# A change to a kernel

A Trainium2 kernel in raw Bass. Each change is traced through the code before it is run; then its result is given, and at the end why.

## The inputs

From the reference program:

~~~python
D_MODEL = 1024
BATCH = 1
SEQ = 256
DEPTH = 1
EPS = 1e-6
ROPE_THETA = 10000.0
Q_BLOCK = 128
A_HEADS = 8
A_HEAD_DIM = 64
A_WIDTH = A_HEADS * A_HEAD_DIM
MOBA_BLOCK = 256
MOBA_TOPK = 3
B_HEADS = 8
B_NOPE = 64
B_ROPE = 32
B_QK = B_NOPE + B_ROPE
B_V = 64
B_Q_RANK = 384
B_KV_RANK = 256
B_WIDTH = B_HEADS * B_V
D_FF = 4 * D_MODEL
IN_SPLITS = (A_WIDTH, A_WIDTH, A_WIDTH, B_Q_RANK, B_KV_RANK, B_ROPE, D_MODEL, D_MODEL)
IN_WIDTH = sum(IN_SPLITS)
kernel_name = "hybrid_gated_moba_mla_block"
_drawn_inputs = setup_inputs
def setup_inputs(seed: int = 0) -> dict:
    key = jax.random.key(seed)
    ks = jax.random.split(key, 15)
    def dense(k, fan_in, shape):
        return jax.random.normal(k, shape, jnp.float32) * fan_in ** -0.5
    def gain(k, shape):
        return 1.0 + 0.02 * jax.random.normal(k, shape, jnp.float32)
    return {
        "x": jax.random.normal(ks[0], (BATCH, SEQ, D_MODEL), jnp.float32),
        "g_mix": gain(ks[1], (DEPTH, D_MODEL)),
        "w_in": dense(ks[2], D_MODEL, (DEPTH, D_MODEL, IN_WIDTH)),
        "b_gate": 0.02 * jax.random.normal(ks[3], (DEPTH, 2, D_MODEL), jnp.float32),
        "g_cq": gain(ks[4], (DEPTH, B_Q_RANK)),
        "w_q_up": dense(ks[5], B_Q_RANK, (DEPTH, B_Q_RANK, B_HEADS * B_QK)),
        "g_ckv": gain(ks[6], (DEPTH, B_KV_RANK)),
        "w_kv_up": dense(ks[7], B_KV_RANK, (DEPTH, B_KV_RANK, B_HEADS * (B_NOPE + B_V))),
        "w_o_a": dense(ks[8], A_WIDTH, (DEPTH, A_WIDTH, D_MODEL)),
        "w_o_b": dense(ks[9], B_WIDTH, (DEPTH, B_WIDTH, D_MODEL)),
        "w_out": dense(ks[10], D_MODEL, (DEPTH, D_MODEL, D_MODEL)),
        "g_mlp": gain(ks[11], (DEPTH, D_MODEL)),
        "w_ff1": dense(ks[12], D_MODEL, (DEPTH, D_MODEL, D_FF)),
        "w_ff2": dense(ks[13], D_FF, (DEPTH, D_FF, D_MODEL)),
        "g_final": gain(ks[14], (D_MODEL,)),
    }
def setup_inputs(seed=0):
    import zlib
    import numpy as np
    out = dict(_drawn_inputs(seed))
    spreads = {}
    factors = {'g_mix': 8.0, 'b_gate': 8.0, 'g_cq': 8.0, 'g_ckv': 8.0, 'g_mlp': 9.054, 'g_final': 8.278}
    for name, (base, spread) in spreads.items():
        noise = np.random.default_rng([zlib.crc32(name.encode()), seed]).standard_normal(out[name].shape)
        drawn = base * np.exp(spread * noise) if base else spread * noise
        out[name] = jnp.asarray(drawn.astype(out[name].dtype))
    for name, factor in factors.items():
        out[name] = (out[name] * factor).astype(out[name].dtype)
    return out
~~~

## The kernel

This version passes the check below. Parts that the changes do not touch are left out, as marked.

~~~python
from contextlib import ExitStack
import numpy as np
import concourse.bass as bass
from concourse import mybir
F32 = mybir.dt.float32
F32R = mybir.dt.float32r
BF16 = mybir.dt.bfloat16
ALU = mybir.AluOpType
ACT = mybir.ActivationFunctionType
AX_X = mybir.AxisListType.X
P = 128
SEQ, D = 256, 1024
TT = SEQ // P
KT = D // P
A_HEADS, A_DIM = 8, 64
A_WIDTH = A_HEADS * A_DIM
B_HEADS, B_NOPE, B_ROPE, B_V = 8, 64, 32, 64
B_QK = B_NOPE + B_ROPE
Q_RANK, KV_RANK = 384, 256
D_FF = 4 * D
EPS = 1e-6
ROPE_THETA = 10000.0
SCALE_A = float(A_DIM) ** -0.5
SCALE_B = float(B_QK) ** -0.5
MASKED = -3.0e38
ROOT_D = float(D) ** 0.5
QUART = 256
HALF = 512
COL_QA, COL_KA, COL_VA = 0, A_WIDTH, 2 * A_WIDTH
COL_CQ = 3 * A_WIDTH
COL_CKV = COL_CQ + Q_RANK
CKV_W = KV_RANK + B_ROPE
COL_GATE = COL_CKV + CKV_W
CQ, CKV, KA, QA, VA, QB0, QB1, KVB0, KVB1, GATE0 = range(10)
NGATE = 2 * D // HALF
CHUNKS = GATE0 + NGATE
SHAPE = {CQ: (Q_RANK, KT), CKV: (CKV_W, KT), KA: (HALF, KT), QA: (HALF, KT), VA: (HALF, KT),
         QB0: (4 * B_QK, 3), QB1: (4 * B_QK, 3), KVB0: (HALF, 2), KVB1: (HALF, 2)}
SHAPE.update({GATE0 + n: (HALF, KT) for n in range(NGATE)})
SLOTS = 4
SLOT_W = 2048
UNITS_OF = {}
_u = 0
for _c in range(CHUNKS):
    _n = 2 if SHAPE[_c][1] == KT else 1
    UNITS_OF[_c] = (_u, _n, SHAPE[_c][1] // _n)
    _u += _n
U_GATE = UNITS_OF[GATE0][0]
U_WO = _u
U_OUT = U_WO + 4
U_FF = U_OUT + 4
# ... lines 52 to 66 stand in the diff
QK_BANK = (7, 4, 5, 6)
Y_BANK = (2, 0, 2, 0)
WARM_UP = 36
ROW_BANK = (2, 3, 0, 1)
U_BANK = 4
S3, S1, S2, S4, A11, A12, A22, A21 = range(8)
LEFTS = 7 * P
B11, T1, B21, B22, T3, T2, T4 = range(7)
P1, P2, P3, P4, P5, P6, P7 = 5, 2, 1, 6, 0, 3, 7
PRODUCTS = ((P1, A11, B11), (P4, A22, T4), (P7, S3, T3), (P5, S1, T1), (P2, A12, B21), (P6, S2, T2), (P3, S4, B22))
FAST = FF_CHUNKS - 1
def rope_tables(dim):
    half = dim // 2
    inv = np.power(np.float32(ROPE_THETA), -np.arange(half, dtype=np.float32) / np.float32(half))
    ang = np.arange(SEQ, dtype=np.float32)[:, None] * inv.astype(np.float32)[None, :]
    cos, sin = np.cos(ang).astype(np.float32), np.sin(ang).astype(np.float32)
    c = np.concatenate([cos, cos], axis=1).reshape(TT, P, dim).transpose(1, 0, 2)
    s = np.concatenate([-sin, sin], axis=1).reshape(TT, P, dim).transpose(1, 0, 2)
    return np.ascontiguousarray(np.stack([c, s], axis=1))
def hybrid_block(nc, x, g_mix, w_in, b_gate, g_cq, w_q_up, g_ckv, w_kv_up, w_o_a, w_o_b, w_out,
                 g_mlp, w_ff1, w_ff2, g_final, rope_a, rope_b, out):
    x_v = x[0].rearrange("(t p) d -> p t d", p=P)
    out_v = out[0].rearrange("(t p) d -> p t d", p=P)
    w_in_v = w_in[0].rearrange("(k p) n -> p k n", p=P)
    w_q_v = w_q_up[0].rearrange("(k p) n -> p k n", p=P)
    w_kv_v = w_kv_up[0].rearrange("(k p) n -> p k n", p=P)
    w_o_v = [w_o_a[0].rearrange("(k p) n -> p k n", p=P), w_o_b[0].rearrange("(k p) n -> p k n", p=P)]
    w_out_v = w_out[0].rearrange("(k p) n -> p k n", p=P)
    w1_v = w_ff1[0].rearrange("(k p) n -> p k n", p=P)
    with ExitStack() as ctx:
        def sb(name, shape, dt):
            return ctx.enter_context(nc.sbuf_tensor(name, shape, dt))
        def sem(name):
            return ctx.enter_context(nc.semaphore(name))
# ... lines 101 to 110 left out
        prob = sb("prob", [P, 4, HALF], F32)
# ... lines 112 to 116 left out
        ident_h = sb("ident_h", [P, P], BF16)
        causal = sb("causal", [P, P], BF16)
# ... lines 119 to 123 left out
        negmax = sb("negmax", [P, NG, 4], F32)
        rowsum = sb("rowsum", [P, 4, 8], F32)
        rrow = sb("rrow", [P, 4, 8], F32)
# ... lines 127 to 135 left out
        ps = ctx.enter_context(nc.psum_tensor("ps", [P, 8, HALF], F32))
        N_MIX, N_CQ, N_CKV, N_MLP, N_FIN = 0, 2, 4, 6, 8
        R_QA, R_QB = 10, 12
# ... lines 139 to 143 left out
        oT_hi = lat_hi[:, :, :].rearrange("p (path k) s -> p path k s", path=2)
        oT_lo = lat_lo[:, :, :].rearrange("p (path k) s -> p path k s", path=2)
# ... lines 146 to 151 left out
        final_rows = qkT_b[:, 0, :, :].rearrange("p (t a) b -> p t (a b)", t=TT)
        x_landed = [sem(f"x_landed{t}") for t in range(TT)]
        gmix_landed = sem("gmix_landed")
        gcol_landed = sem("gcol_landed")
        tab_landed = sem("tab_landed")
        bias_landed = sem("bias_landed")
        grow_landed = sem("grow_landed")
        first_landed = sem("first_landed")
        raw_landed = [sem(f"raw_landed{s}") for s in range(SLOTS)]
        out_stored = sem("out_stored")
        zeroed = sem("zeroed")
        const_ready = sem("const_ready")
        whi_ready = sem("whi_ready")
        wlo_ready = sem("wlo_ready")
        chunk_half = sem("chunk_half")
        w2_used = sem("w2_used")
        x_turned = sem("x_turned")
        xT_hi_done = sem("xT_hi_done")
        xT_lo_done = sem("xT_lo_done")
        chunk_done = sem("chunk_done")
        act_read = sem("act_read")
        ssq_done = sem("ssq_done")
        var_done = sem("var_done")
        rstd_done = sem("rstd_done")
        lat_rows = sem("lat_rows")
        latT = sem("latT")
        latT_hi = sem("latT_hi")
        latT_lo = sem("latT_lo")
        rope_part = sem("rope_part")
        rows_dve = sem("rows_dve")
        rows_act = sem("rows_act")
        krope_done = sem("krope_done")
# ... lines 184 to 189 stand in the diff
        pT_ready = sem("pT_ready")
        pv_done = sem("pv_done")
        rrow_ready = sem("rrow_ready")
        p_scaled = sem("p_scaled")
        oT_hi_done = sem("oT_hi_done")
        oT_lo_done = sem("oT_lo_done")
        gate_lin = sem("gate_lin")
        gate_done = sem("gate_done")
        y_done = sem("y_done")
        m_part = sem("m_part")
        m_rows = sem("m_rows")
        m_turned = sem("m_turned")
        mT_hi = sem("mT_hi")
        mT_lo = sem("mT_lo")
        mix_done = sem("mix_done")
        res_done = sem("res_done")
        h_rows = sem("h_rows")
        h_turned = sem("h_turned")
        hT_hi = sem("hT_hi")
        hT_lo = sem("hT_lo")
        u_done = sem("u_done")
        u_act = sem("u_act")
        u_sq = sem("u_sq")
        u_turned = sem("u_turned")
        uT_hi_done = sem("uT_hi_done")
        uT_lo_done = sem("uT_lo_done")
        ff_done = sem("ff_done")
        w1_hi = sem("w1_hi")
        w1_lo = sem("w1_lo")
        w2_hi = sem("w2_hi")
        w2_lo = sem("w2_lo")
        last_hi = sem("last_hi")
# ... lines 222 to 251 left out
        def used(u):
            for c in range(CHUNKS):
                first, n, _ = UNITS_OF[c]
# ... lines 255 to 263 left out
        def bcast(ap, n):
            return ap.unsqueeze(1).broadcast_to([P, n, ap.shape[-1]])
        def unit_source(u):
            for c in range(CHUNKS):
                first, n, kts = UNITS_OF[c]
                if first <= u < first + n:
# ... lines 270 to 274 left out
                    col = {CQ: COL_CQ, CKV: COL_CKV, KA: COL_KA, QA: COL_QA, VA: COL_VA}.get(
                        c, COL_GATE + (c - GATE0) * HALF)
                    return w_in_v[:, k0:k0 + kts, col:col + w]
            if u < U_OUT:
                n, path = divmod(u - U_WO, 2)
                return w_o_v[path][:, :, n * HALF:(n + 1) * HALF]
# ... lines 281 to 289 left out
        def _(sp):
            def load_unit(u):
                s, src = u % SLOTS, unit_source(u)
                dst = raw[:, s, 0:unit_width(u)].rearrange("p (k n) -> p k n", k=src.shape[1])
                if u >= SLOTS:
                    sp.wait_ge(wlo_ready, 2 * (u - SLOTS) + 2)
                if u == 0:
                    half = src.shape[1] // 2
                    sp.dma_start(dst[:, 0:half, :], src[:, 0:half, :]).then_inc(first_landed, 16)
                    dst, src = dst[:, half:, :], src[:, half:, :]
                sp.dma_start(dst, src).then_inc(raw_landed[s], 16)
            def ff_slot(j):
                return raw[:, (U_FF + j) % SLOTS, :]
            def load_w1(c, p):
# ... lines 304 to 307 left out
                cols = c * HALF + p * 256
                sp.dma_start(ff_slot(p).rearrange("p (k n) -> p k n", k=KT),
                             w1_v[:, :, cols:cols + 256]).then_inc(raw_landed[(U_FF + p) % SLOTS], 16)
# ... lines 311 to 351 left out
        def _(pool):
            pool.memset(ident[:, :], 0.0).then_inc(zeroed, 1)
            pool.memset(ident_h[:, :], 0.0).then_inc(zeroed, 1)
            pool.memset(causal[:, :], 0.0).then_inc(zeroed, 1)
            pool.memset(neg_half[:, :], -0.5).then_inc(zeroed, 1)
            pool.wait_ge(zeroed, 4)
            for m in (ident, ident_h):
                pool.affine_select(out=m[:, :], in_=m[:, :], compare_op=ALU.not_equal, fill=1.0, base=0,
                                   pattern=[[-1, P]], channel_multiplier=1).then_inc(const_ready, 1)
            pool.affine_select(out=causal[:, :], in_=causal[:, :], compare_op=ALU.is_ge, fill=MASKED, base=0,
                               pattern=[[-1, P]], channel_multiplier=1).then_inc(const_ready, 1)
            with nc.allow_non_contiguous_dma(reason="columns of gains, a few KB"):
# ... lines 364 to 369 left out
            def inverse_root(src, dst, w, width, rest=EPS):
                pool.tensor_scalar(var[:, dst:dst + w], src, 1.0 / width, rest, ALU.mult,
                                   ALU.add).then_inc(var_done, 1)
                n_var[0] += 1
                pool.wait_ge(var_done, n_var[0])
                pool.tensor_tensor(rstd[:, dst:dst + w], var[:, dst:dst + w], neg_half[:, 0:w],
# ... lines 376 to 378 left out
            def scaled(src, dst, factor):
                pool.tensor_scalar(rstd[:, dst:dst + TT], rstd[:, src:src + TT], factor, None,
# ... lines 381 to 394 left out
            pool.wait_ge(scored, NG // 2)
            pool.dma_start(g_mlp_row, g_mlp[0].partition_broadcast(P)).then_inc(grow_landed, 16)
            pool.dma_start(g_fin_row, g_final.partition_broadcast(P)).then_inc(grow_landed, 16)
            def sum_blocks(c, p):
# ... lines 399 to 401 left out
                pool.dma_start(raw[:, s, HALF:2 * HALF], rows_of[:, 0, 0:HALF], accum_op=ALU.add)\
                    .then_inc(t1_summed[p], 16)
                pool.wait_ge(t3_landed[p], 16 * c)
                pool.dma_start(t3_raw[:, p, :], rows_of[:, 1, HALF:D], accum_op=ALU.add)\
                    .then_inc(t3_summed[p], 16)
            for t in range(TT):
                first = ssq[:, SSQ_MLP + 2 * t:SSQ_MLP + 2 * t + 1]
                pool.wait_ge(ssq_done, 6 + 2 * t + 1)
                pool.tensor_scalar(var[:, 10:11], first, 1.0 / D, EPS, ALU.mult, ALU.add).then_inc(var_done, 1)
# ... lines 411 to 431 left out
        def _(act):
            def copy(dst, src, scale=1.0):
                return nc.scalar.activation(dst, src, ACT.Copy, scale=scale)
# ... lines 435 to 446 left out
            def squares(src, n, col, junk):
                nc.scalar.activation(junk, src, ACT.Square, accum_out=ssq[:, col:col + 1]).then_inc(ssq_done, 1)
# ... lines 449 to 451 left out
            def qkT_copy(e):
                act.wait_ge(qk_turned, e + 1)
                bank = QK_BANK[e % 4]
                src = ps[:, bank, :].rearrange("p (b s) -> p b s", b=4)
                if e < 4:
                    which, t = 1 - e // 2, e % 2
                    copy(qkT_a[:, which, :, t * P:(t + 1) * P], src).then_inc(qkT_ready, 1)
                else:
                    which, c, t = (e - 4) // 4, (e - 4) % 4 // 2, e % 2
                    copy(qkT_b[0:B_QK, which, 4 * c:4 * c + 4, t * P:(t + 1) * P],
                         src[0:B_QK, :, :]).then_inc(qkT_ready, 1)
            def up_rows(c, t):
                src = chunk(c, t).rearrange("p (h n) -> p h n", h=4)
                slot = 2 * ((c - QB0) % 2) + t
                dst = rows[:, slot, 0:4 * B_QK].rearrange("p (h n) -> p h n", h=4)
                if c >= KVB0:
# ... lines 468 to 471 left out
                    copy(v_b[:, t, h * B_V:(h + 4) * B_V].rearrange("p (h n) -> p h n", h=4),
                         src[:, :, B_NOPE:B_NOPE + B_V], r)
# ... lines 474 to 477 left out
                copy(dst[:, :, 0:B_NOPE], src[:, :, 0:B_NOPE], r).then_inc(rows_act, 1)
# ... lines 479 to 481 left out
            with nc.allow_non_contiguous_dma(reason="a column of gains, 4 KB"):
                act.dma_start(gcol[:, 0:KT], g_mix[0].rearrange("(k p) -> p k", p=P)).then_inc(gmix_landed, 16)
            act.wait_ge(zeroed, 4)
            nc.scalar.activation(rrow[:, 0, 0:TT], neg_half[:, :], ACT.Exp)
# ... lines 486 to 505 left out
            for t in range(TT):
                squares(cq_rows[:, t, :], Q_RANK, N_CQ + t, prob[:, 2 + t, 0:Q_RANK])
# ... lines 508 to 512 left out
            act.wait_ge(lat_rows, 4)
            for t in range(TT):
                squares(ckv_rows[:, t, :], KV_RANK, N_CKV + t, prob[:, 2 + t, 0:KV_RANK])
            high_unit(7)
            act.wait_ge(gcol_landed, 32)
            for k in range(5):
                if k % 2 == 0:
                    act.wait_ge(latT, k // 2 + 1)
                copy(lat_hi[:, k, :], ps[:, 4 + k // 2, (k % 2) * SEQ:(k % 2 + 1) * SEQ],
                     gcol[:, KT + k:KT + k + 1]).then_inc(latT_hi, 1)
            high_unit(8)
            high_unit(9)
            high_unit(10)
            qkT_copy(0)
            qkT_copy(1)
            high_unit(11)
            high_unit(12)
            qkT_copy(2)
            qkT_copy(3)
            for t in range(TT):
                copy(v_a[:, t, :], chunk(VA, t), rstd[:, N_MIX + t:N_MIX + t + 1]).then_inc(act_read, 1)
            high_unit(13)
            up_both(QB0)
            high_unit(14)
            up_both(QB1)
            high_unit(15)
            qkT_copy(4)
            qkT_copy(5)
            up_both(KVB0)
            high_unit(16)
            qkT_copy(6)
            qkT_copy(7)
# ... lines 545 to 557 stand in the diff
            def tanh_rows(q):
                for t in range(TT):
                    act.wait_ge(gate_lin, TT * q + t + 1)
                    nc.scalar.activation(gates[:, t, q * HALF:(q + 1) * HALF],
                                         gates[:, t, q * HALF:(q + 1) * HALF], ACT.Tanh,
                                         scale=0.5).then_inc(gate_done, 1)
            def oT_high(j):
                path, t = divmod(j, 2)
                act.wait_ge(pv_done, O_GROUP[j] + 1)
                copy(oT_hi[:, path, :, t * P:(t + 1) * P],
                     ps[:, O_BANK, :].rearrange("p (b s) -> p b s", b=4)).then_inc(oT_hi_done, 1)
            def pT_copy(g):
                act.wait_ge(p_turned, g + 1)
                if g >= 2:
                    act.wait_ge(pv_done, g - 1)
                copy(prob[:, 2 + g % 2, :], ps[:, T_BANK[g % 2], :]).then_inc(pT_ready, 1)
            up_both(KVB1)
            qkT_copy(8)
            qkT_copy(9)
            high(U_GATE + AHEAD, 0)
            qkT_copy(10)
            qkT_copy(11)
            high(U_GATE + AHEAD, 1)
            for pair in range(PAIRS):
                if 2 * pair - 1 in O_GROUP:
                    oT_high(O_GROUP.index(2 * pair - 1))
                exps(2 * pair)
                exps(2 * pair + 1)
                high(U_GATE + AHEAD + 1 + pair, 0)
                pT_copy(2 * pair)
                pT_copy(2 * pair + 1)
                high(U_GATE + AHEAD + 1 + pair, 1)
                if pair in (2, 4):
                    tanh_rows(pair // 2 - 1)
            oT_high(3)
            tanh_rows(NGATE - 2)
            high_unit(U_GATE + AHEAD + 1 + PAIRS)
# ... lines 595 to 608 left out
            def res_squares(i, done, col):
                act.wait_ge(done, i + 1)
                t, n = divmod(i, 2)
                squares(xs[:, t, n * HALF:(n + 1) * HALF], HALF, col + i, prob[:, i, :])
# ... lines 613 to 625 left out
            def relu(c, p):
                act.wait_ge(u_done, c * 2 + p + 1)
                nc.scalar.activation(prob[:, p, :], ps[:, 4 + p, :], ACT.Relu).then_inc(u_act, 1)
# ... lines 629 to 654 left out
            def relu_square(c, p):
                act.wait_ge(u_done, c * 2 + p + 1)
                nc.scalar.activation(prob[:, p, :], ps[:, U_BANK, :], ACT.Relu).then_inc(u_act, 1)
                act.wait_ge(u_act, c * 2 + p + 1)
                nc.scalar.activation(rows[:, 2 * p + 1, :], prob[:, p, :], ACT.Square).then_inc(u_sq, 1)
# ... lines 660 to 713 left out
            def final_act(t, n):
# ... lines 715 to 719 left out
                cols = slice(n * HALF, (n + 1) * HALF)
                copy(final_rows[:, t, cols], final_rows[:, t, cols],
# ... lines 722 to 730 left out
            squares(xs[:, 1, HALF:HALF + QUART], QUART, SSQ_FIN + 3, prob[:, 3, 0:QUART])
# ... lines 732 to 736 left out
        def _(dve):
# ... lines 738 to 750 left out
            def rotate(src, dst, tab, t, r, heads, dim, tmp_a, tmp_b, done, before):
# ... lines 752 to 754 left out
                shape = dict(h=heads)
                a = tmp_a.rearrange("p (h n) -> p h n", **shape)
                b = tmp_b.rearrange("p (h n) -> p h n", **shape)
                cos, sin = bcast(tab[:, 0, t, :], heads), bcast(tab[:, 1, t, :], heads)
                nc.vector.scalar_tensor_tensor(out=a, in0=src, scalar=r, in1=cos, op0=ALU.mult, op1=ALU.mult)
                nc.vector.scalar_tensor_tensor(out=b[:, :, 0:half], in0=src[:, :, half:dim], scalar=r,
                                               in1=sin[:, :, 0:half], op0=ALU.mult, op1=ALU.mult)
                nc.vector.scalar_tensor_tensor(out=b[:, :, half:dim], in0=src[:, :, 0:half], scalar=r,
# ... lines 763 to 766 left out
                nc.vector.tensor_tensor(dst, a, b, ALU.add).then_inc(done, 1)
            def rotate_a(c):
                for t in range(TT):
                    src = chunk(c, t).rearrange("p (h n) -> p h n", h=A_HEADS)
                    col = (N_MIX if c == KA else R_QA) + t
                    slot = 2 * (c - KA) + t
                    rotate(src, rows[:, slot, :].rearrange("p (h n) -> p h n", h=A_HEADS), tab_a, t,
                           rstd[:, col:col + 1], A_HEADS, A_DIM, prob[:, 0, :],
                           prob[:, 1, :], rows_dve, slot)
            def rotate_qb(c):
                for t in range(TT):
                    src = chunk(c, t).rearrange("p (h n) -> p h n", h=4)[:, :, B_NOPE:B_QK]
                    slot = 2 * (c - QB0) + t
                    dve.wait_ge(rows_act, slot + 1)
                    dst = rows[:, slot, 0:4 * B_QK].rearrange("p (h n) -> p h n", h=4)[:, :, B_NOPE:B_QK]
                    rotate(src, dst, tab_b, t, rstd[:, R_QB + t:R_QB + t + 1], 4, B_ROPE,
                           prob[:, 0, 0:4 * B_ROPE], prob[:, 1, 0:4 * B_ROPE], rows_dve, 4 + slot)
            def spread_kb(c):
                for t in range(TT):
                    slot = 2 * (c - KVB0) + t
                    dve.wait_ge(qk_turned, 4 + slot + 1)
                    dst = rows[:, slot, 0:4 * B_QK].rearrange("p (h n) -> p h n", h=4)[:, :, B_NOPE:B_QK]
                    nc.vector.tensor_copy(dst, bcast(k_rope[:, t, :], 4)).then_inc(rows_dve, 1)
# ... lines 790 to 798 left out
            for u in range(1, 7):
                low_unit(u)
            dve.wait_ge(tab_landed, 32)
            dve.wait_ge(rstd_done, RSTD_MIX)
            for t in range(TT):
                dve.wait_ge(lat_rows, 3 + t)
                rotate(chunk(CKV, t)[:, KV_RANK:CKV_W].rearrange("p (h n) -> p h n", h=1),
                       k_rope[:, t:t + 1, :], tab_b, t, rstd[:, N_MIX + t:N_MIX + t + 1], 1, B_ROPE,
                       k_tmp[:, 0, :], k_tmp[:, 1, :], krope_done, t)
            low_unit(7)
            dve.wait_ge(gcol_landed, 32)
            for k in range(5):
                dve.wait_ge(latT_hi, min(k // 2 * 2 + 2, 5))
                nc.vector.scalar_tensor_tensor(out=lat_lo[:, k, :],
                                               in0=ps[:, 4 + k // 2, (k % 2) * SEQ:(k % 2 + 1) * SEQ],
                                               scalar=gcol[:, KT + k:KT + k + 1],
                                               in1=lat_hi[:, k, :].bitcast(F32),
                                               op0=ALU.mult, op1=ALU.subtract).then_inc(latT_lo, 1)
            low_unit(8)
            rotate_a(KA)
            low_unit(9)
            low_unit(10)
            dve.wait_ge(rstd_done, RSTD_QA)
            rotate_a(QA)
            low_unit(11)
            low_unit(12)
            low_unit(13)
            dve.wait_ge(rstd_done, RSTD_QB)
            rotate_qb(QB0)
            low_unit(14)
            rotate_qb(QB1)
            low_unit(15)
# ... lines 831 to 851 stand in the diff
                                        ALU.mult).then_inc(p_scaled, 1)
            def oT_low(j):
                path, t = divmod(j, 2)
                dve.wait_ge(oT_hi_done, j + 1)
                nc.vector.tensor_tensor(oT_lo[:, path, :, t * P:(t + 1) * P],
                                        ps[:, O_BANK, :].rearrange("p (b s) -> p b s", b=4),
                                        oT_hi[:, path, :, t * P:(t + 1) * P].bitcast(F32),
                                        ALU.subtract).then_inc(oT_lo_done, 1)
            def gate_rows(q):
                for t in range(TT):
                    g = gates[:, t, q * HALF:(q + 1) * HALF]
                    nc.vector.scalar_tensor_tensor(out=g, in0=chunk(GATE0 + q, t),
                                                   scalar=rstd[:, N_MIX + t:N_MIX + t + 1], in1=g,
                                                   op0=ALU.mult, op1=ALU.add).then_inc(gate_lin, 1)
# ... lines 866 to 872 stand in the diff
                p_scale(2 * pair + 1)
                low_unit(U_GATE + AHEAD + 1 + pair)
                if pair % 2 == 1:
                    if pair == 1:
                        dve.wait_ge(bias_landed, 32)
                    gate_rows(pair // 2)
            oT_low(3)
            low_unit(U_GATE + AHEAD + 1 + PAIRS)
            gate_rows(NGATE - 1)
            def gated(i):
                t, n = divmod(i, 2)
                if i:
                    dve.wait_ge(m_rows, i)
                for path in range(2):
                    q = 2 * path + n
                    dve.wait_ge(gate_done, TT * q + t + 1)
                    dve.wait_ge(y_done, 2 * i + path + 1)
                    m = nc.vector.scalar_tensor_tensor(out=prob[:, path, :],
                                                       in0=gates[:, t, q * HALF:(q + 1) * HALF],
                                                       scalar=1.0, in1=ps[:, Y_BANK[i] + path, :],
                                                       op0=ALU.add, op1=ALU.mult)
                m.then_inc(m_part, 1)
                dve.wait_ge(m_part, i + 1)
                nc.vector.tensor_tensor(rows[:, i, :], prob[:, 0, :], prob[:, 1, :], ALU.add)\
                    .then_inc(m_rows, 1)
            def turned_low(j, hi_done, ready, t, half, scale):
                dve.wait_ge(hi_done, j + 1)
                nc.vector.scalar_tensor_tensor(out=xT_lo[:, 4 * half:4 * half + 4, t * P:(t + 1) * P],
                                               in0=ps[:, 4 + j, :].rearrange("p (b s) -> p b s", b=4),
                                               scalar=scale,
                                               in1=xT_hi[:, 4 * half:4 * half + 4, t * P:(t + 1) * P].bitcast(F32),
                                               op0=ALU.mult, op1=ALU.subtract).then_inc(ready, 1)
# ... lines 905 to 917 left out
            def residual(i, done, ready):
# ... lines 919 to 921 left out
                nc.vector.tensor_tensor(xr, ps[:, ROW_BANK[i], :], xr, ALU.add).then_inc(ready, 1)
# ... lines 923 to 956 left out
            def block_sums(c, p, first=False):
# ... lines 958 to 963 left out
                nc.vector.tensor_tensor(t2, b12, b22, ALU.add).then_inc(t_part, 1)
                dve.wait_ge(t_part, c * 2 + p - 1)
                nc.vector.tensor_tensor(t4, t2, b21, ALU.add).then_inc(t24_ready, 1)
# ... lines 967 to 991 left out
            def left_sums(c, p):
# ... lines 993 to 995 left out
                nc.vector.tensor_tensor(r[:, S3:S1 + 1, :], r[:, A11:A22 + 1:2, :], bcast(r[:, A21, :], 2),
                                        ALU.subtract).then_inc(s_part, 1)
                dve.wait_ge(s_part, n + 1)
                nc.vector.tensor_tensor(r[:, S2, :], r[:, S1, :], r[:, A11, :], ALU.add).then_inc(s_part, 1)
# ... lines 1000 to 1009 left out
            def add_rows0(t):
# ... lines 1011 to 1014 left out
                for n in range(2):
                    xr = xs[:, t, n * HALF:(n + 1) * HALF]
                    nc.vector.tensor_tensor(xr, ps[:, ROW_BANK[2 * t + n], :], xr, ALU.add).then_inc(rows0_read, 1)
            def combine_banks():
# ... lines 1019 to 1021 left out
                nc.vector.tensor_tensor(c11, ps[:, P2, :], c11, ALU.add).then_inc(bank_read, 1)
# ... lines 1023 to 1025 left out
                nc.vector.scalar_tensor_tensor(out=q_sum, in0=ps[:, P5, :], scalar=-1.0, in1=v_sum, op0=ALU.mult,
                                               op1=ALU.add).then_inc(bank_read, 1)
                nc.vector.scalar_tensor_tensor(out=c12, in0=ps[:, P3, :], scalar=-1.0, in1=c12, op0=ALU.mult,
                                               op1=ALU.add).then_inc(bank_read, 1)
                nc.vector.tensor_tensor(c21, ps[:, P4, :], c21, ALU.add).then_inc(bank_read, 1)
                dve.wait_ge(bank_read, 5)
                nc.vector.tensor_tensor(c21, ps[:, P7, :], c21, ALU.add).then_inc(bank_read, 1)
                nc.vector.scalar_tensor_tensor(out=c22, in0=ps[:, P7, :], scalar=-1.0, in1=c22, op0=ALU.mult,
                                               op1=ALU.add).then_inc(bank_read, 1)
            def combine_rows():
                c11, c12, c21, c22 = (xs[:, t, n * HALF:(n + 1) * HALF] for t in range(TT) for n in range(2))
                dve.wait_ge(bank_read, 7)
                nc.vector.tensor_tensor(c11, c11, p1_copy, ALU.add).then_inc(comb_part, 1)
                nc.vector.tensor_tensor(c12, c12, q_sum, ALU.add).then_inc(comb_part, 1)
                nc.vector.tensor_tensor(c21, c21, v_sum, ALU.subtract).then_inc(comb_part, 1)
                nc.vector.tensor_tensor(c22, c22, q_sum, ALU.add).then_inc(comb_part, 1)
                dve.wait_ge(comb_part, 4)
            def square(c, p):
                dve.wait_ge(u_act, c * 2 + p + 1)
                nc.vector.scalar_tensor_tensor(out=prob[:, 2 + p, :], in0=ps[:, 4 + p, :], scalar=0.0,
                                               in1=prob[:, p, :], op0=ALU.max, op1=ALU.mult)\
# ... lines 1047 to 1095 left out
            def gain(n):
                cols = slice(n * HALF, (n + 1) * HALF)
                dve.wait_ge(fin_res, n + 1)
                nc.vector.tensor_tensor(final_rows[:, 0, cols], xs[:, 0, cols], g_fin_row[:, cols],
                                        ALU.mult).then_inc(fin_gain, 1)
            def sum_three(t, a, b, c):
                nc.vector.scalar_tensor_tensor(out=var[:, N_FIN + t:N_FIN + t + 1], in0=ssq[:, a:a + 1], scalar=b,
                                               in1=ssq[:, c:c + 1], op0=ALU.add, op1=ALU.add).then_inc(fin_sum, 1)
# ... lines 1104 to 1115 left out
            nc.vector.tensor_tensor(tail, ps[:, U_BANK, 0:QUART], tail, ALU.add).then_inc(fin_res, 1)
            dve.wait_ge(fin_res, 5)
            nc.vector.scalar_tensor_tensor(out=prob[:, 0, 0:QUART], in0=tail, scalar=1.0, in1=tail,
# ... lines 1119 to 1129 left out
        def _(pe):
            def product(dst, a_hi, a_lo, b_hi, b_lo, start, stop):
                nc.tensor.matmul(dst, a_hi, b_hi, start=start, stop=False)
                nc.tensor.matmul(dst, a_hi, b_lo, start=False, stop=False)
                return nc.tensor.matmul(dst, a_lo, b_hi, start=False, stop=stop)
            def turn(bank, srcs, width, done):
                for b, src in enumerate(srcs):
                    m = nc.tensor.transpose(ps[0:width, bank, b * P:(b + 1) * P], src, ident[:, :])
# ... lines 1138 to 1167 left out
            def turn_qk(e):
                slot = e % 4
                pe.wait_ge(rows_dve, e + 1)
                if e >= 4:
                    pe.wait_ge(rows_act, e - 4 + 1)
                    pe.wait_ge(qkT_ready, e - 3)
                    turn(QK_BANK[e % 4], blocks(rows[:, slot, 0:4 * B_QK], B_QK), B_QK, qk_turned)
                else:
                    turn(QK_BANK[e % 4], blocks(rows[:, slot, :]), P, qk_turned)
# ... lines 1177 to 1181 left out
                turn(5, [tiles[k][:, t, :] for k in (2, 3) for t in range(TT)], P, latT)
                turn(6, [tiles[k][:, t, :] for k in (4,) for t in range(TT)], P, latT)
            pe.wait_ge(const_ready, 3)
            for _ in range(WARM_UP):
                nc.tensor.matmul(ps[:, 0, 0:P], ident_h[:, :], causal[:, :], start=True, stop=True)
            for t in range(TT):
                pe.wait_ge(x_landed[t], 16)
            for b in range(4):
                turn(4 + b, [xs[:, t, k * P:(k + 1) * P] for k in (2 * b, 2 * b + 1) for t in range(TT)],
                     P, x_turned)
            for k in range(KT):
                pe.wait_ge(xT_lo_done, k + 1)
                proj(CQ, k)
            proj_all(CKV)
            proj_all(KA, 0, 6)
            turn_latents()
            proj_all(KA, 6)
            proj_all(QA, 0, 6)
            pe.wait_ge(latT_lo, 2)
            turn_qk(0)
            turn_qk(1)
            proj_all(QA, 6)
            proj_all(VA, 0, 6)
            pe.wait_ge(latT_lo, 5)
            turn_qk(2)
            turn_qk(3)
            proj_all(VA, 6)
            proj_all(QB0)
            proj_all(QB1)
            turn_qk(4)
            turn_qk(5)
            proj_all(KVB0)
# ... lines 1214 to 1235 stand in the diff
                    dst = ps[:, S_BANK + i % 2, i // 2 * keys:(i // 2 + 1) * keys]
                    if path == 0:
                        b = h % 2 * A_DIM
# ... lines 1239 to 1246 stand in the diff
                if g == 0:
                    pe.wait_ge(qkT_ready, 12)
# ... lines 1249 to 1285 stand in the diff
                    turn_p(g + 1)
                proj(GATE0 + slot // KT, slot % KT)
            def mixer_out(i):
                t, n = divmod(i, 2)
                for path in range(2):
                    u = U_WO + 2 * n + path
                    if t == 0:
                        pe.wait_ge(wlo_ready, 2 * u + 2)
                    if path == 0:
                        if i == 0:
                            pe.wait_ge(oT_lo_done, 4)
                            pe.wait_ge(gate_lin, TT * (NGATE - 1))
                        elif i == 1:
                            pe.wait_ge(gate_lin, TT * NGATE)
                        else:
                            pe.wait_ge(m_part, i - 1)
                    for k in range(4):
                        m = product(ps[:, Y_BANK[i] + path, :], oT_hi[:, path, k, t * P:(t + 1) * P],
                                    oT_lo[:, path, k, t * P:(t + 1) * P],
                                    whi[:, u % SLOTS, k * HALF:(k + 1) * HALF],
                                    wlo[:, u % SLOTS, k * HALF:(k + 1) * HALF], k == 0, k == 3)
                    m.then_inc(y_done, 1)
            def turn_m(i):
                pe.wait_ge(m_rows, i + 1)
                if i == 0:
                    pe.wait_ge(p_ready, NG)
                turn(4 + i, blocks(rows[:, i, :]), P, m_turned)
            def out_proj(i, k0, k1):
                t, n = divmod(i, 2)
                for k in range(k0, k1):
                    u = U_OUT + 2 * n + k // 4
                    if t == 0 and k % 4 == 0:
# ... lines 1318 to 1345 left out
            def mlp_in(p):
                s = (U_FF + p) % SLOTS
                four = ps[:, U_BANK, :].rearrange("p (b s) -> p b s", b=4)
                for f, dst in enumerate((four[:, 0:4:3, :], four[:, 1:3, :])):
                    for k in range(KT):
                        w = slice(k * 256 + f * P, k * 256 + (f + 1) * P)
                        h_hi, h_lo = (h[:, k, :].rearrange("p (t s) -> p t s", t=TT) for h in (xT_hi, xT_lo))
                        m = product(dst, whi[:, s, w], wlo[:, s, w], h_hi, h_lo, k == 0, k == KT - 1)
                return m
            def mlp_out_rows(t, p):
                s = (U_FF + 2 + p) % SLOTS
                for f in range(2):
                    a = (slice(None), 2 * p + f, slice(t * P, (t + 1) * P))
                    for n in range(2):
                        w = slice(f * D + n * HALF, f * D + (n + 1) * HALF)
# ... lines 1361 to 1363 left out
            def mlp_out_last(t, p, n):
# ... lines 1365 to 1367 left out
                for part in range(1 + halves):
                    for f in range(2):
                        w = slice(f * D + n * HALF, f * D + (n + 1) * HALF)
                        bank, cols = ROW_BANK[2 * t + n], slice(0, HALF)
                        if halves:
                            w = slice(w.start + part * QUART, w.start + (part + 1) * QUART)
                            bank, cols = (bank, U_BANK)[part], slice(0, QUART)
                        b = ((A11, A21), (A12, A22))[f][t]
                        a = slice(b * P, (b + 1) * P)
                        m = product(ps[:, bank, cols], left_hi_of[p][:, a], left_lo_of[p][:, a], whi[:, s, w],
# ... lines 1378 to 1385 left out
            def mlp_products(c, p, first=False, end=False):
# ... lines 1387 to 1389 left out
                for bank, a, b in PRODUCTS:
                    if first and bank in ROW_BANK:
                        pe.wait_ge(rows0_read, ROW_BANK.index(bank) + 1)
                    a = slice(a * P, (a + 1) * P)
                    if b < T3:
                        w = slice(b * HALF, (b + 1) * HALF)
# ... lines 1396 to 1398 left out
                    else:
                        w = slice((b - T2) * HALF, (b - T2 + 1) * HALF)
# ... lines 1401 to 1403 left out
            def mlp_in_rows(t, p, k0=0, k1=KT):
                s = (U_FF + p) % SLOTS
                for k in range(k0, k1):
                    w = slice(k * 256, (k + 1) * 256)
# ... lines 1408 to 1411 left out
            def turn_u(t):
                pe.wait_ge(u_sq, t + 1)
                turn(6 + t, blocks(prob[:, 2 + t, :]), P, u_turned)
# ... lines 1415 to 1486 left out
~~~

## The check

Each version is built for the chip and then run in the instruction-level simulator with its race detector on. The run must end, and the outputs must be finite and agree with the reference within bounds. A version can fail by a data race, a semaphore race, a deadlock, NaN or inf, wrong values, a read of memory that it has not written, or a refusal by the build. The simulator fills memory that was never written with NaN and refuses most reads of bytes that still belong to an earlier tile.

## Change 1, to the kernel above

~~~diff
--- before.py
+++ after.py
@@ -52,15 +52,14 @@
 FF_CHUNKS = D_FF // HALF
 UNITS = U_FF + 4 * FF_CHUNKS
 AHEAD = SLOTS - 1
-GROUPS = [(path, t, range(h, h + (4 >> t))) for path in range(2) for t in range(TT)
-          for h in range(0, 8, 4 >> t)]
+GROUPS = [(path, t, range(h + odd, h + (8 >> t), 2)) for path in range(2) for t in range(TT)
+          for h in range(0, 8, 8 >> t) for odd in range(2)]
 NG = len(GROUPS)
 PAIRS = NG // 2
 SCORE_SLOT = (3, 8, 12, 16, 21, 25)
 TURN_SLOT = (7, 11, 15, 20, 24, 28)
 VALUE_SLOT = (8, 12, 16, 21, 25, 29)
 S_BANK = 4
-S_HALF = HALF // 2
 O_GROUP = [max(g for g in range(NG) if GROUPS[g][:2] == (path, t)) for path in range(2) for t in range(TT)]
 T_BANK = (6, 4)
 O_BANK = 7
@@ -184,6 +183,7 @@
         qk_turned = sem("qk_turned")
         qkT_ready = sem("qkT_ready")
         scored = sem("scored")
+        masked = sem("masked")
         max_ready = sem("max_ready")
         p_ready = sem("p_ready")
         p_turned = sem("p_turned")
@@ -545,13 +545,12 @@
             def exps(g):
                 path, t, heads = GROUPS[g]
                 keys = P * (t + 1)
-                act.wait_ge(max_ready, g // 2 + 1)
+                act.wait_ge(max_ready, g + 1)
                 if g >= 2:
                     act.wait_ge(p_turned, g - 1)
                 for i, h in enumerate(heads):
-                    col = g % 2 * S_HALF + i // 2 * keys
-                    e = nc.scalar.activation(prob[:, g % 2, i * keys:(i + 1) * keys],
-                                             ps[:, S_BANK + i % 2, col:col + keys], ACT.Exp,
+                    cols = slice(i * keys, (i + 1) * keys)
+                    e = nc.scalar.activation(prob[:, g % 2, cols], ps[:, S_BANK + g % 2, cols], ACT.Exp,
                                              bias=negmax[:, g, i:i + 1],
                                              accum_out=rowsum[:, 2 * path + t, h:h + 1])
                 e.then_inc(p_ready, 1)
@@ -831,21 +830,22 @@
             dve.wait_ge(krope_done, 2)
             spread_kb(KVB0)
             low_unit(16)
-            def row_max(pair):
-                heads = GROUPS[2 * pair][2]
-                n = len(heads)
-                top = negmax[:, 2 * pair:2 * pair + 2, 0:n]
-                dve.wait_ge(scored, pair + 1)
-                nc.vector.tensor_reduce(top.rearrange("p g (j b) -> p b (g j)", b=2) if n == 4 else
-                                        top.rearrange("p g b -> p b g"),
-                                        ps[:, S_BANK:S_BANK + 2, :].rearrange("p b (j k) -> p b j k", j=n),
-                                        AX_X, ALU.max, negate=True).then_inc(max_ready, 1)
+            def row_max(g):
+                path, t, heads = GROUPS[g]
+                keys, n = P * (t + 1), len(heads)
+                src = ps[:, S_BANK + g % 2, :].rearrange("p (h k) -> p h k", h=n)
+                diag = src[:, :, t * P:keys]
+                dve.wait_ge(scored, g // 2 + 1)
+                nc.vector.tensor_tensor(diag, diag, bcast(causal[:, :], n), ALU.add).then_inc(masked, 1)
+                dve.wait_ge(masked, g + 1)
+                nc.vector.tensor_reduce(negmax[:, g, 0:n], src, AX_X, ALU.max, negate=True).then_inc(max_ready, 1)
             def p_scale(g):
                 path, t, heads = GROUPS[g]
                 keys, n = P * (t + 1), len(heads)
-                r = rrow[:, 2 * path + t, heads[0]:heads[0] + n]
+                of = slice(heads[0], heads[-1] + 1, 2)
+                r = rrow[:, 2 * path + t, of]
                 dve.wait_ge(p_ready, g + 1)
-                nc.vector.reciprocal(r, rowsum[:, 2 * path + t, heads[0]:heads[0] + n]).then_inc(rrow_ready, 1)
+                nc.vector.reciprocal(r, rowsum[:, 2 * path + t, of]).then_inc(rrow_ready, 1)
                 dve.wait_ge(rrow_ready, g + 1)
                 p = prob[:, g % 2, :].rearrange("p (h k) -> p h k", h=n)
                 nc.vector.tensor_tensor(p, p, r.unsqueeze(2).broadcast_to([P, n, keys]),
@@ -866,7 +866,8 @@
             spread_kb(KVB1)
             low_unit(U_GATE + AHEAD)
             for pair in range(PAIRS):
-                row_max(pair)
+                row_max(2 * pair)
+                row_max(2 * pair + 1)
                 if 2 * pair - 1 in O_GROUP:
                     oT_low(O_GROUP.index(2 * pair - 1))
                 p_scale(2 * pair)
@@ -1214,22 +1215,14 @@
             turn_qk(6)
             turn_qk(7)
             proj_all(KVB1)
-            def masks(pair):
-                t = GROUPS[2 * pair][1]
+            def scores(pair):
+                path, t, _ = GROUPS[2 * pair]
                 keys = P * (t + 1)
+                heads = [h for both in zip(GROUPS[2 * pair][2], GROUPS[2 * pair + 1][2]) for h in both]
                 if pair == 0:
                     pe.wait_ge(qkT_ready, 11)
                 else:
                     pe.wait_ge(pT_ready, 2 * pair)
-                n = HALF // keys
-                for b in range(2):
-                    dst = ps[:, S_BANK + b, :].rearrange("p (j k) -> p j k", j=n)[:, :, t * P:keys]
-                    nc.tensor.matmul(dst, ident_h[:, :], bcast(causal[:, :], n), start=True, stop=False,
-                                     skip_group_check=True)
-            def scores(pair):
-                path, t, _ = GROUPS[2 * pair]
-                keys = P * (t + 1)
-                heads = [h for g in (2 * pair, 2 * pair + 1) for h in GROUPS[g][2]]
                 if pair == NG // 4:
                     pe.wait_ge(qkT_ready, 12)
                 for i, h in enumerate(heads):
@@ -1239,8 +1232,7 @@
                         q, k = (qkT_a[b:b + A_DIM, w, h // 2, :] for w in range(2))
                     else:
                         q, k = (qkT_b[0:B_QK, w, h, :] for w in range(2))
-                    m = nc.tensor.matmul(dst, q[:, t * P:(t + 1) * P], k[:, 0:keys], start=False, stop=True,
-                                         skip_group_check=True)
+                    m = nc.tensor.matmul(dst, q[:, t * P:(t + 1) * P], k[:, 0:keys], start=True, stop=True)
                 m.then_inc(scored, 1)
             def turn_p(g):
                 pe.wait_ge(p_scaled, g + 1)
@@ -1249,37 +1241,33 @@
                 elif g % 2 == 0:
                     pe.wait_ge(pT_ready, g - 1)
                 turn(T_BANK[g % 2], blocks(prob[:, g % 2, :]), P, p_turned)
-            def values(g):
-                path, t, heads = GROUPS[g]
-                pe.wait_ge(pT_ready, g + 1)
-                if g == 0:
+            def values(pair):
+                path, t, _ = GROUPS[2 * pair]
+                pe.wait_ge(pT_ready, 2 * pair + 2)
+                if pair == 0:
                     pe.wait_ge(act_read, 2)
-                if g == NG // 2:
+                if pair == PAIRS // 2:
                     pe.wait_ge(rows_act, 8)
-                if g - 1 in O_GROUP:
-                    pe.wait_ge(oT_lo_done, O_GROUP.index(g - 1) + 1)
+                if 2 * pair - 1 in O_GROUP:
+                    pe.wait_ge(oT_lo_done, O_GROUP.index(2 * pair - 1) + 1)
                 v = (v_a, v_b)[path]
-                for i in range(0, len(heads), 2):
+                for i in range(len(GROUPS[2 * pair][2])):
                     for kb in range(t + 1):
-                        for j in (i, i + 1):
-                            h, b = heads[j], j * (t + 1) + kb
+                        for g in (2 * pair, 2 * pair + 1):
+                            h, b = GROUPS[g][2][i], i * (t + 1) + kb
                             m = nc.tensor.matmul(ps[h % 2 * 64:h % 2 * 64 + 64, O_BANK, h // 2 * P:(h // 2 + 1) * P],
                                                  v[:, kb, h * 64:(h + 1) * 64],
                                                  prob[:, 2 + g % 2, b * P:(b + 1) * P],
                                                  start=(kb == 0), stop=(kb == t))
-                m.then_inc(pv_done, 1)
+                m.then_inc(pv_done, 2)
             for slot in range(NGATE * KT):
                 if slot in (1, 2):
                     turn_qk(6 + 2 * slot)
                     turn_qk(7 + 2 * slot)
                 if slot in SCORE_SLOT:
-                    masks(SCORE_SLOT.index(slot))
+                    scores(SCORE_SLOT.index(slot))
                 if slot in VALUE_SLOT:
-                    g = 2 * VALUE_SLOT.index(slot)
-                    values(g)
-                    values(g + 1)
-                if slot in SCORE_SLOT:
-                    scores(SCORE_SLOT.index(slot))
+                    values(VALUE_SLOT.index(slot))
                 if slot in TURN_SLOT:
                     g = 2 * TURN_SLOT.index(slot)
                     turn_p(g)
~~~

### Trace

1. The diff, in order.
 - `GROUPS`: a pair now splits its heads by parity. `S_HALF` goes.
 - `masked`: a new semaphore.
 - `exps`: waits `max_ready >= g + 1` and reads one bank, `S_BANK + g % 2`.
 - `row_max`: takes one group, adds `causal` in place in PSUM, then reduces into `negmax`.
 - `p_scale`: `rowsum` and `rrow` are taken with step 2.
 - DVE loop: two `row_max` calls per pair.
 - `masks` goes. `scores` takes over its waits and a new head order, with `start=True, stop=True`.
 - `values` takes a pair, and `pv_done` rises by 2. Slot order becomes scores, then values.

2. `GROUPS` by hand. For t=0, h=0 the groups are range(0,8,2) = 0,2,4,6 and range(1,8,2) = 1,3,5,7. For t=1 they are (0,2), (1,3), (4,6), (5,7). That is 6 per path, so NG = 12 and PAIRS = 6, as before. `O_GROUP` = 1, 5, 7, 11, also as before. Group sizes remain 4 and 2, so `negmax[P, NG, 4]` still fits. No printed line still uses `S_HALF`; the left-out lines cannot be checked.

3. `scores`. `zip` for pair 0 gives heads 0,1,...,7; for pair 1 it gives 0,1,2,3; for pair 2, 4,5,6,7. The matmul destination is bank `S_BANK + i % 2`, column `i // 2 * keys`. Even heads, which form group 2*pair, land in bank 4 at index i//2; odd heads land in bank 5. `exps(g)` reads bank 4 + g%2, columns i*keys, where i is the head's index in its group. Pair 2, head 6: i=2 in `scores`, bank 4, column 256; in group 4 it has index 1, column 256. The layouts agree.

4. Do the flags hold? Each score matmul is a whole group now. `start=True` clears the bank's bits, not its data (the Trainium skill, PSUM page), and no other group is open in bank 4 or 5, so finished columns keep their data. Path 0 uses rows `b = h % 2 * A_DIM`, so the two row tiles go to two banks: even heads at row 0 to bank 4, odd heads at row 64 to bank 5. The rule against different row tiles in one bank is kept. 4 × 128 or 2 × 256 columns fill all 512, so the reduction reads no unwritten column.

5. Which waits went with `masks`? `qkT_ready >= 11` for pair 0 and `pT_ready >= 2 * pair` otherwise are now at the head of `scores`. Pair 0: `turn_qk(9)` and `(10)` used banks 4 and 5; the 11th `qkT_copy` covers both. Pair 1: `pT_ready >= 2` means `pT_copy(1)`, the reader of `T_BANK[1]` = 4, is done. It also implies `p_turned` 2, `p_scaled` 2 and `p_ready` 2, so both exps reads and both DVE passes over the banks are over. The last, pair 5, waits for 10, likewise.

6. The new read of `causal` on DVE: who orders it after Pool's `affine_select`? DVE has no printed `const_ready` wait here. `row_max` waits `scored >= g // 2 + 1`, raised by a PE matmul that follows `pe.wait_ge(const_ready, 3)`. The three Pool increments sum to exactly 3, the third being the one on `causal`. The chain Pool, PE, DVE closes it.

7. Operands of the mask add. `diag` is fp32 PSUM, in and out; `causal` is bf16 SBUF, broadcast to [P, n, P]. One PSUM tensor input and a 4-byte write are both allowed for VectorE. Each stream is converted to fp32 within the engine. Only one input is in SBUF, so the two-quadrant hang does not apply. For t=1, `src[:, :, 128:256]` is [P, 2, 128], which matches. `causal` keeps 0 where partition >= column and the partitions are queries, so the sense is right. MASKED in bf16 is about -3e38, below FLT_MAX in size; adding a score stays finite.

8. The DRAIN does not make a same-engine read-after-write safe. Between the add and the reduction stand `.then_inc(masked, 1)` and `dve.wait_ge(masked, g + 1)`. Calls come as g = 0,1; 2,3; ... 10,11, so `masked` is g+1 exactly at each. `max_ready` goes to 12 the same way, and each `exps(g)` waits for its own count.

9. Can DVE and ACT collide in one bank? After `row_max(0)`, ACT may read bank 4 while DVE runs `row_max(1)` on bank 5. These are different banks. `exps(1)` waits `max_ready >= 2`, after DVE has left bank 5. PE after scoring: `turn_p(2*pair)` writes bank 6, and `turn_p(2*pair + 1)` writes bank 4 only after `p_scaled` 2*pair+2, hence after both exps. At the end `turn_m(0)` writes bank 4 and waits `p_ready >= NG`; `turn_m(1)` follows it on PE for bank 5. No collision on the printed lines.

10. `p_scale`: t=0, odd group: slice(1, 8, 2) gives 1,3,5,7, four values; t=1: slice(4, 7, 2) gives 4,6. `exps(1)` may write `rowsum` heads 1,3,... while DVE reads heads 0,2,4,6 of the same row. The bytes interleave but never overlap: each is a separate 4-byte word. `p_ready >= g + 1` orders the words actually read. A detector that judged only enclosing ranges would object; the bytes themselves give no race.

11. `values`. Pair 0 waits `pT_ready >= 2`, so both `prob[:, 2]` and `prob[:, 3]` are filled. For t=1, i=0: kb=0 does head 0 then head 1, kb=1 the same. Head 0 writes partitions 0-63 and head 1 writes 64-127 of bank 7. These are different quadrants, so one group's `start` clears no bits of the other. Block b = i*(t+1)+kb matches the transposes of `prob[:, g % 2]`. The last trip, pair 5: i=1, kb=1, g=11, head 7, b=3.

12. `pv_done` by 2: values 2,4,...,12. `pT_copy(2)` waits 1 and `pT_copy(3)` waits 2, both met only by pair 0's end; `pT_copy(4)` waits 3, met at 4. `oT_high` waits 2, 6, 8, 12, all reached. Is a step of 2 legal on a matmul? The Trainium skill's overview lists compute semaphores as incrementing by 1, beside DMA's 16. It shows no refusal for another step, and `then_inc` takes an amount. This remains a residual build risk, not a shown failure.

13. Deadlock. Slot 8: `scores(1)` waits `pT_ready >= 2`; `turn_p(0)` and `turn_p(1)` ran in slot 7 and the ACT copies for g < 2 need no `pv_done`. `values(0)` follows and raises `pv_done` to 2, freeing `oT_high(0)`. DVE's `row_max(2)`, `row_max(3)` need `scored` 2, already issued, then `oT_low(0)`. `values(1)` in slot 12 waits `oT_lo_done >= 1`. Middle: slot 16 issues `scores(3)` (needs 6 copies, turned in slot 15), then `values(2)` gives `pv_done` 6; `oT_low(1)` comes before `values(3)` in slot 21. Last: scores in slot 25, turn in 28, `values(5)` in 29, then `oT_high(3)`. The moved `rows_act` wait is at pair 3, the old g = 6. Every wait has an earlier source.

14. Weighing. Layout, flags, bank ownership and counts all close. The riskiest new access is the DVE in-place add to a score bank while ACT is reading scores; `act.wait_ge(max_ready, g + 1)` with one bank per group closes it, and `scored` closes the read of `causal`. What remains are the increment of 2 and the interleaved `rowsum` words, neither shown to fail. The forecast is that it passes.

Verdict before the run: it passes the check (chance of passing: 83 in 100).

### Result

The version passed the check. It also gave the right result on a Trainium2 chip.

## Why change 1 passed

A near version failed with a data race:

~~~text
PsumBankConflict: PSUM bank conflict (core 0): Activation READ(ps) and the earlier DVE WRITE(ps) both use PSUM bank 4, partitions 0-31, and nothing orders them: the earlier instruction is DVE instruction #96 and engine Activation is only synchronized with DVE instructions through #95.
Prior Instruction I-1101 : DVE TensorTensor wait:S[scored]>=1 out=[dt.float32@ps_set+2304:[[4096, 128], [512, 2], [1, 256]]] in=[dt.float32@ps_set+2304:[[4096, 128], [512, 2], [1, 256]], dt.bfloat16@causal_set:[[128, 128], [0, 2], [0, 2], [1, 128]]] op=AluOpType.add  update:S[masked]++1
[cut]
~~~

From that version to this one (the hunks that bear on the fault; 2 others are left out):

~~~diff
--- before.py
+++ after.py
@@ -53,6 +53,6 @@
 UNITS = U_FF + 4 * FF_CHUNKS
 AHEAD = SLOTS - 1
-GROUPS = [(path, t, range(h, h + (4 >> t))) for path in range(2) for t in range(TT)
-          for h in range(0, 8, 4 >> t)]
+GROUPS = [(path, t, range(h + odd, h + (8 >> t), 2)) for path in range(2) for t in range(TT)
+          for h in range(0, 8, 8 >> t) for odd in range(2)]
 NG = len(GROUPS)
 PAIRS = NG // 2
@@ -551,7 +550,6 @@
                     act.wait_ge(p_turned, g - 1)
                 for i, h in enumerate(heads):
-                    col = g % 2 * S_HALF + i // 2 * keys
-                    e = nc.scalar.activation(prob[:, g % 2, i * keys:(i + 1) * keys],
-                                             ps[:, S_BANK + i % 2, col:col + keys], ACT.Exp,
+                    cols = slice(i * keys, (i + 1) * keys)
+                    e = nc.scalar.activation(prob[:, g % 2, cols], ps[:, S_BANK + g % 2, cols], ACT.Exp,
                                              bias=negmax[:, g, i:i + 1],
                                              accum_out=rowsum[:, 2 * path + t, h:h + 1])
@@ -835,20 +833,18 @@
             def row_max(g):
                 path, t, heads = GROUPS[g]
-                keys, n = P * (t + 1), len(heads) // 2
-                src = ps[:, S_BANK:S_BANK + 2, g % 2 * S_HALF:(g % 2 + 1) * S_HALF]\
-                    .rearrange("p b (j k) -> p b j k", j=n)
-                diag = src[:, :, :, t * P:keys]
-                mask = causal[:, :].unsqueeze(1).unsqueeze(1).broadcast_to([P, 2, n, P])
+                keys, n = P * (t + 1), len(heads)
+                src = ps[:, S_BANK + g % 2, :].rearrange("p (h k) -> p h k", h=n)
+                diag = src[:, :, t * P:keys]
                 dve.wait_ge(scored, g // 2 + 1)
-                nc.vector.tensor_tensor(diag, diag, mask, ALU.add).then_inc(masked, 1)
+                nc.vector.tensor_tensor(diag, diag, bcast(causal[:, :], n), ALU.add).then_inc(masked, 1)
                 dve.wait_ge(masked, g + 1)
-                nc.vector.tensor_reduce(negmax[:, g, 0:2 * n].rearrange("p (j b) -> p b j", b=2), src, AX_X,
-                                        ALU.max, negate=True).then_inc(max_ready, 1)
+                nc.vector.tensor_reduce(negmax[:, g, 0:n], src, AX_X, ALU.max, negate=True).then_inc(max_ready, 1)
             def p_scale(g):
                 path, t, heads = GROUPS[g]
                 keys, n = P * (t + 1), len(heads)
-                r = rrow[:, 2 * path + t, heads[0]:heads[0] + n]
+                of = slice(heads[0], heads[-1] + 1, 2)
+                r = rrow[:, 2 * path + t, of]
                 dve.wait_ge(p_ready, g + 1)
-                nc.vector.reciprocal(r, rowsum[:, 2 * path + t, heads[0]:heads[0] + n]).then_inc(rrow_ready, 1)
+                nc.vector.reciprocal(r, rowsum[:, 2 * path + t, of]).then_inc(rrow_ready, 1)
                 dve.wait_ge(rrow_ready, g + 1)
                 p = prob[:, g % 2, :].rearrange("p (h k) -> p h k", h=n)
@@ -1223,5 +1219,5 @@
                 path, t, _ = GROUPS[2 * pair]
                 keys = P * (t + 1)
-                heads = [h for g in (2 * pair, 2 * pair + 1) for h in GROUPS[g][2]]
+                heads = [h for both in zip(GROUPS[2 * pair][2], GROUPS[2 * pair + 1][2]) for h in both]
                 if pair == 0:
                     pe.wait_ge(qkT_ready, 11)
~~~

The easiest place to break is PSUM banks 4 and 5, where DVE now masks scores in place while ACT reads other scores. The PSUM page gives the rule: two engines in one bank and 32-partition quadrant at once collide, even at disjoint columns.

In the near version each `row_max(g)` covered both banks, `ps[:, S_BANK:S_BANK + 2, ...]`, and took half of each through `g % 2 * S_HALF`. `exps(g)` also read both, through `S_BANK + i % 2`. The message's DVE write starts at `ps_set+2304`, which is 4 × 512 + 256: bank 4, second half. With step 512 over two banks and `wait:S[scored]>=1`, it is the add of `row_max(1)`. ACT was synchronized only through #95, likely the reduction for group 0, so the unnamed read is likely `exps(0)` in bank 4. Waiting for `max_ready` of its own group said nothing about group 1's add to that bank.

Here a group owns one bank. `GROUPS` splits heads by parity, `zip` keeps even heads at even `i` in `scores`, and both `row_max` and `exps` use `S_BANK + g % 2`. So `act.wait_ge(max_ready, g + 1)` follows all DVE work of that pair in the bank; the next pair's add waits on `scored`, whose matmuls wait `pT_ready >= 2 * pair`.

The trace in hindsight. The forecast was right. Step 9 decided it: after `row_max(0)` ACT reads bank 4 while DVE works in bank 5, and `exps(1)` waits for `max_ready` 2. That is the separation the near version lacked; steps 3 and 5 supply the layout and the reuse wait. 

The pass settles two open doubts for the checker: the `pv_done` step of 2 in step 12 was accepted, and the interleaved `rowsum` words of step 10 raised no race. The stated chip result was also right. No chip result is given for the near version. Step 2's remark on `S_HALF` left the omitted lines open, and the build succeeded.

To carry over. When masking or other DVE writes are moved into PSUM banks that ACT reads per group, check that each group's reads and writes stay within a bank its own semaphore covers; disjoint columns of a shared bank are not enough.
